# A change to a kernel

A Trainium2 kernel in raw Bass. Each change is traced through the code before it is run; then its result is given, and at the end why.

## The inputs

From the reference program:

~~~python
D_MODEL = 1024
BATCH = 1
SEQ = 256
DEPTH = 2
DEC_BATCH = 1
DEC_SEQ = 1024
PAST_LEN = 256
GRID_W = 64
N_HEADS = 16
HEAD_DIM = D_MODEL // N_HEADS
WIN_H = 8
WIN_W = 16
Q_BW = WIN_W
KEY_BW = 2 * WIN_W
CTX_QBLOCK = 128
D_FF = ((8 * D_MODEL // 3 + 255) // 256) * 256
N_BANDS = 16
PE_DIM = 1 + 2 * N_BANDS
FILT_W = 64
MOD_SHIFT = 0.05
DECAY_MIN = math.log(1e2) / 1.5
DECAY_MAX = math.log(1e2) / 0.3
N_HY = (DEPTH + 1) // 2
N_NA = DEPTH // 2
ALPHA = (2 * DEPTH) ** 0.25
BETA = (8 * DEPTH) ** -0.25
LN_EPS = 1e-5
kernel_name = "hyena_natten_deepnorm_dit_step"
_drawn_inputs = setup_inputs
def setup_inputs(seed: int = 0) -> dict:
    key = jax.random.key(seed)
    ks = iter(jax.random.split(key, 40))
    f32 = jnp.float32
    def nrm(shape, scale):
        return jax.random.normal(next(ks), shape, f32) * scale
    D = D_MODEL
    return {
        "x_prompt": nrm((BATCH, SEQ, D), 1.0),
        "x_sample": nrm((DEC_BATCH, DEC_SEQ, D), 1.0),
        "cache_k": nrm((DEC_BATCH, N_NA, N_HEADS, PAST_LEN, HEAD_DIM), 1.0),
        "cache_v": nrm((DEC_BATCH, N_NA, N_HEADS, PAST_LEN, HEAD_DIM), 1.0),
        "c": nrm((DEC_BATCH, D), 1.0),
        "c_ctx": nrm((D,), 1.0),
        "ada_w": nrm((DEPTH, D, 6 * D), 0.5 * D ** -0.5),
        "ada_b": nrm((DEPTH, 6 * D), 0.02),
        "ln1_g": 1.0 + nrm((DEPTH, D), 0.02),
        "ln1_b": nrm((DEPTH, D), 0.02),
        "ln2_g": 1.0 + nrm((DEPTH, D), 0.02),
        "ln2_b": nrm((DEPTH, D), 0.02),
        "ffn_w_in": nrm((DEPTH, D, 2 * D_FF), D ** -0.5),
        "ffn_w_out": nrm((DEPTH, D_FF, D), BETA * D_FF ** -0.5),
        "hy_w_in": nrm((N_HY, D, 3 * D), D ** -0.5),
        "hy_sconv_w": nrm((N_HY, 3, 3 * D), 3 ** -0.5),
        "hy_sconv_b": nrm((N_HY, 3 * D), 0.02),
        "hy_pe_w1": nrm((N_HY, PE_DIM, FILT_W), PE_DIM ** -0.5),
        "hy_pe_b1": nrm((N_HY, FILT_W), 0.02),
        "hy_pe_w2": nrm((N_HY, FILT_W, FILT_W), FILT_W ** -0.5),
        "hy_pe_b2": nrm((N_HY, FILT_W), 0.02),
        "hy_pe_w3": nrm((N_HY, FILT_W, 2 * D), FILT_W ** -0.5),
        "hy_sin_freq": 1.0 + nrm((N_HY, 2, FILT_W), 0.1),
        "hy_decay": jax.random.uniform(next(ks), (N_HY, 2 * D), f32, DECAY_MIN, DECAY_MAX),
        "hy_bias": nrm((N_HY, D), 1.0),
        "hy_w_out": nrm((N_HY, D, D), BETA * D ** -0.5),
        "na_w_qkv": nrm((N_NA, D, 3 * D), D ** -0.5),
        "na_rpb": nrm((N_NA, N_HEADS, 2 * WIN_H - 1, 2 * WIN_W - 1), 0.1),
        "na_w_out": nrm((N_NA, D, D), BETA * D ** -0.5),
    }
def setup_inputs(seed=0):
    import zlib
    import numpy as np
    out = dict(_drawn_inputs(seed))
    spreads = {}
    factors = {'cache_k': 8.0, 'cache_v': 7.547, 'na_rpb': 64.0}
    for name, (base, spread) in spreads.items():
        noise = np.random.default_rng([zlib.crc32(name.encode()), seed]).standard_normal(out[name].shape)
        drawn = base * np.exp(spread * noise) if base else spread * noise
        out[name] = __import__('jax').numpy.asarray(drawn.astype(out[name].dtype))
    for name, factor in factors.items():
        out[name] = (out[name] * factor).astype(out[name].dtype)
    return out
~~~

## The kernel

This version passes the check below. Parts that the changes do not touch are left out, as marked.

~~~python
import concourse.bass as bass
from concourse import mybir
from collections import namedtuple
from contextlib import ExitStack
import math
import numpy as np
F32 = mybir.dt.float32
F32R = mybir.dt.float32r
BF16 = mybir.dt.bfloat16
ALU = mybir.AluOpType
ACT = mybir.ActivationFunctionType
AX = mybir.AxisListType
D = 1024
KT = D // 128
LS, LP = 1024, 256
TOK = LS + LP
CHUNKS = ((0, 512), (512, 1024), (1024, TOK))
PARTS = ((0, LS), (LS, TOK))
DFF = 2816
FC = DFF // 256
NH, HD = 16, 64
# ... lines 22 to 29 left out
RPB_H, RPB_W = 23, 63
# ... lines 31 to 37 left out
def hyena_natten_step(nc, t):
    ctx = ExitStack()
    with ctx:
        names = [0]
        def sb(name, shape, dt=F32, where=ctx):
            names[0] += 1
            return where.enter_context(nc.sbuf_tensor(f"{name}_{names[0]}", shape, dt))
        def sem(name, where=ctx):
            names[0] += 1
            if where is ctx:
                return ctx.enter_context(nc.semaphore(f"{name}_{names[0]}"))
            handle = nc.alloc_semaphore(f"{name}_{names[0]}")
            stage_sems.append(handle)
            return handle
# ... lines 52 to 63 left out
        conv_p = par[:, 0:96].rearrange("p (t n) -> p t n", n=4)
# ... lines 65 to 82 left out
        x0_d = dram("x0_d", (KT, 128, TOK))
# ... lines 84 to 90 left out
        w_loaded = [sem("w_loaded0"), sem("w_loaded1")]
        w_hi, w_split, w_used = sem("w_hi"), sem("w_split"), sem("w_used")
        v_out = [sem("v_out0"), sem("v_out1")]
        def at(c, i=None, n=0):
            return c if i is None or n == 0 else i * n + c
        def load_entry(sp, c, src, i=None, n=0, width=1024):
            if c >= 2:
                sp.wait_ge(w_split, at(c - 1, i, n))
            sp.dma_start(raw[:, c % 2, 0:width], src).then_inc(w_loaded[c % 2], 16)
        def split_hi(act, c, i=None, n=0, width=1024, used=None):
            s = c % 2
            act.wait_ge(w_loaded[s], at(16 * (c // 2) + 16, i, 8 * n))
            if used is not None:
                act.wait_ge(w_used, used)
            elif c >= 2:
                act.wait_ge(w_used, at(c - 1, i, n))
            act.activation(wh[:, s, 0:width], raw[:, s, 0:width], ACT.Copy).then_inc(w_hi, 1)
# ... lines 108 to 112 left out
        def products(pe, c, blocks, chunks, start=True, stop=True):
            for c0, c1 in chunks:
                for b, (blk, xh, xl, out) in enumerate(blocks):
                    for term, (w, x) in enumerate(((wh, xh), (wh, xl), (wl, xh))):
                        last = pe.matmul(out[:, c0:c1], w[:, c % 2, blk * 128:blk * 128 + 128], x[:, c0:c1],
                                         start=start and b == 0 and term == 0,
                                         stop=stop and b == len(blocks) - 1 and term == 2)
            return last
# ... lines 121 to 124 left out
        def modulation(dve, done, layer, sc, sh, ln):
            m0 = layer * 48
            scale, shift = mod[:, m0 + sc * 8:m0 + sc * 8 + 8, :], mod[:, m0 + sh * 8:m0 + sh * 8 + 8, :]
            dve.tensor_scalar(aff[:, 0, :, :], scale, 1.0, None, ALU.add).then_inc(done, 1)
            dve.wait_ge(done, 1)
            if ln is None:
                dve.tensor_copy(aff[:, 1, :, :], shift).then_inc(done, 4)
            else:
                g = ln_p[:, ln, :].unsqueeze(2).to_broadcast([128, 8, 2])
                b = ln_p[:, ln + 1, :].unsqueeze(2).to_broadcast([128, 8, 2])
                dve.tensor_tensor(aff[:, 1, :, :], aff[:, 0, :, :], b, ALU.mult).then_inc(done, 1)
                dve.wait_ge(done, 2)
                dve.tensor_tensor(aff[:, 1, :, :], aff[:, 1, :, :], shift, ALU.add).then_inc(done, 1)
                dve.tensor_tensor(aff[:, 0, :, :], aff[:, 0, :, :], g, ALU.mult).then_inc(done, 1)
                dve.tensor_scalar(axs[:, :, :], ln_p[:, ln:ln + 2, :], ALPHA, None, ALU.mult).then_inc(done, 1)
            dve.wait_ge(done, 5)
        e0 = 0
        t_h, t_l = [x[:, :, :].rearrange("p k t -> p (k t)").rearrange("p (n d) -> p n d", n=10) for x in (a_h, a_l)]
        with stage() as st:
            ei = E_FILT
            base = (nc.sbuf_base + 31) // 32 * 32
            sb("arena_f", [128, 25600], F32, st)
            def place(name, at_byte, shape, dt=F32):
                return nc.alloc_sbuf_tensor_at(f"{name}_f", shape, dt, offset=at_byte).ap()
# ... lines 149 to 154 left out
            feats, arg, cyc, hd, hd2 = [place(n, base_a + 5120 * b, [p, TOK])
                                        for b, (n, p) in enumerate((("feats", PE_DIM), ("arg", 128), ("cyc", 128),
# ... lines 157 to 161 left out
            w3h, w3l = [[place(f"{n}{b}", gaps[2 * v + b], [128, 2, 256], F32R) for b in range(2)]
                        for v, n in enumerate(("w3_hi", "w3_lo"))]
# ... lines 164 to 174 left out
            za = place("za", REST, [128, TOK])
            zb = place("zb", REST + 5120, [128, TOK])
            cb = place("silu_c", REST + 10240, [128, 2, 1024])
            acc_a = place("ada_acc", REST + 18432, [128, 24, 2])
            tail = [place(f"t_tail{b}", base_a + 40960 * b, [128, 10, D]) for b in range(2)]
            awr = [tail[b][:, 0:8, 896:1024] for b in range(2)]
            junk = tail[0][:, 0:8, 768:896]
            pg = [st.enter_context(nc.psum_tensor(f"ps_in{g}", [128, 1536], F32)) for g in range(2)]
            pta = st.enter_context(nc.psum_tensor("ps_tr", [128, 1024], F32))
            pt, pa = pta[:, 0:512], pta[:, 512:1024]
            pe_ad = pg[1][:, 1024:1024 + 2 * E_PE]
            m_in, c_in, cv_in, ng_in, mlp_mm, arg_ok, dve_s, silc_ok, sin_ok, hs_hi, hs_ok, w3_hi, w3_ok, zero = [
                sem(n, st) for n in ("m_in", "c_in", "cv_in", "ng_in", "mlp_mm", "arg_ok", "dve_s", "silc_ok", "sin_ok", "hs_hi", "hs_ok",
                                     "w3_hi", "w3_ok", "zero")]
            er_in = [sem(f"er_in{b}", st) for b in range(2)]
            er_ok = sem("er_ok", st)
            f_w = [sem(f"f_w{b}", st) for b in range(2)]
            g_out = [sem(f"g_out{b}", st) for b in range(2)]
            ag_in = [sem(f"ag_in{b}", st) for b in range(E_PE)]
            x_in = [sem(f"x_in{k}", st) for k in range(KT)]
            dec_ok, pe_k, win_ok, ker_ok, pq_v, pq_p, ph_ok, pl_ok, dft, odd_ok, spec_ev, pe_c, mod_ok = [
                sem(n, st) for n in ("dec_ok", "pe_k", "win_ok", "ker_ok", "pq_v", "pq_p", "ph_ok", "pl_ok", "dft", "odd_ok",
                                 "spec_ev", "pe_c", "mod_ok")]
            coef, xh_ok, xm_ok, xl_p, xl_v = [sem(n, st) for n in ("coef", "xh_ok", "xm_ok", "xl_p", "xl_v")]
            z_ok, conv, cst, s_ok, fold, tr, th_ok, tl_ok, s_out, x0_out, a_in, cb_in, cb_ok, ad_ok = [
                sem(n, st) for n in ("z_ok", "conv", "cst", "s_ok", "fold", "tr", "th_ok", "tl_ok", "s_out", "x0_out",
                                 "a_in", "cb_in", "cb_ok", "ad_ok")]
# ... lines 202 to 207 stand in the diff
            def made_pq(eng, g):
                if g < PQ_DVE:
                    eng.wait_ge(pq_v, g + 1)
                else:
                    eng.wait_ge(pq_p, g + 1 - PQ_DVE)
            def bank(s):
                return pg[0][:, s % 3 * 512:s % 3 * 512 + 512]
            def gbank(g):
                return pg[1][:, g % 2 * 512:g % 2 * 512 + 512]
            def basis_part(j, hl):
                return bas[j // 5][:, j % 5, hl, :]
            def made_in(s):
                q, j = s // 10, s % 10
# ... lines 221 to 226 stand in the diff
                return xs[k // 4][:, k % 4, hl, :]
            def x_done(eng, k):
                eng.wait_ge((xl_p, xl_v)[k % 2], k // 2 + 1)
            X_AFTER = {1: (0,), 2: (1,), 4: (2,), 5: (3,), 7: (4,), 9: (5, 6, 7)}
            @block.sync
            def _(sp):
                for dst, src in ((feats[:, :], t["feats"]), (w1[:, :], t["pe_w1"]), (fcol[:, :], t["fcol"]),
                                 (w2[:, :], t["pe_w2"])):
                    sp.dma_start(dst, src).then_inc(m_in, 16)
# ... lines 236 to 257 left out
                for dst, src in ((par[:, :], t["par"]), (ident[:, :], t["ident"])):
                    sp.dma_start(dst, src).then_inc(c_in, 16)
                load_entry(sp, 2, wsrc(2))
                load_entry(sp, 3, wsrc(3))
                for s in range(40):
# ... lines 263 to 282 left out
                    sp.wait_ge(spec_ev, 1 + s + 1)
                    a = j // 2
                    for side, tile in enumerate((a, 4 + (a ^ 1)) if j < 8 else (8, 9)):
# ... lines 286 to 288 left out
                    if s == 28:
                        sp.wait_ge(er_ok, 2 * (16 - E_PE))
                        load_entry(sp, ei, wsrc(ei))
                        load_entry(sp, ei + 1, wsrc(ei + 1))
                for b in range(2):
                    sp.wait_ge(g_out[b], 640)
                sp.sem_inc(x0_out, 1)
# ... lines 296 to 301 left out
                load_ada(1)
                for i in range(4):
                    for cc in range(2):
# ... lines 305 to 323 stand in the diff
                pool.memset(eps[:, :], EPS)
                def basis_lo(j):
                    w = basis_width(j)
# ... lines 327 to 333 left out
                def pq_make(g):
# ... lines 335 to 338 left out
                    pool.tensor_tensor(pq[:, g % 2, 0, :], win[:, g % 2, 0, :], win[:, g % 2, 1, :], ALU.add)
# ... lines 340 to 383 left out
            def _(act):
# ... lines 385 to 399 left out
                def window(g):
                    if g >= 2:
                        made_pq(act, g - 2)
                    act.activation(win[:, g % 2, :, :], dec[:, g // 10 % 2, :, :], ACT.Exp,
                                   scale=negt[:, g % 10:g % 10 + 1]).then_inc(win_ok, 1)
# ... lines 405 to 411 left out
                def odd_half(s):
                    act.wait_ge(dft, s + 1)
                    if s >= 2:
                        act.wait_ge(spec_ev, 1 + s - 1)
                    act.activation(odd[s % 2], bank(s)[:, 256:512], ACT.Copy).then_inc(odd_ok, 1)
                def x_high(k):
# ... lines 418 to 422 left out
                    for p, (p0, p1) in enumerate(PARTS):
                        ins = act.activation(xk(k, 0)[:, p0:p1], xr[k // 4][:, k % 4, 1, p0:p1], ACT.Identity,
                                             scale=aff[:, 0, k, p:p + 1], bias=aff[:, 1, k, p:p + 1])
                    ins.then_inc(xh_ok, 1)
# ... lines 427 to 455 left out
                for s in range(40):
# ... lines 457 to 469 left out
                    if q == 3 and j < 2:
                        split_hi(act, ei + j)
# ... lines 472 to 475 left out
                def high(i, cc, r):
                    b0, b1, src = TR[r]
                    act.wait_ge(tr, 1 + i * 6 + (3 * cc + r + 1))
                    act.activation(t_h[:, b0:b1, slice(i * 256 + 128 * cc, i * 256 + 128 * cc + 128)],
                                   src[:, 0:128 * (b1 - b0)].rearrange("p (b c) -> p b c", c=128),
                                   ACT.Copy).then_inc(th_ok, 1)
                for i in range(4):
# ... lines 483 to 492 stand in the diff
                                dst = za
                            elif role == 1:
                                act.wait_ge(x0_out, 1 + i * 32 + 16 * cc)
                                dst = zb
                            else:
                                act.wait_ge(s_out, i * 32 + (16 * cc + 16))
# ... lines 499 to 507 stand in the diff
                def phase(layer, h):
                    n, p = 2 * layer + h, (FILT, 128)[layer]
                    c0, c1 = HALVES[h]
# ... lines 511 to 514 left out
                    dve.tensor_scalar(a, ps_mlp[h][0:p, 0:640], fcol[0:p, layer:layer + 1],
                                      fcol[0:p, layer + 2:layer + 3], ALU.add, ALU.mult).then_inc(dve_s, 1)
                    dve.wait_ge(dve_s, 5 * n + 1)
                    dve.tensor_scalar(c, a, 1.0 / (2 * math.pi), MAGIC, ALU.mult, ALU.add).then_inc(dve_s, 1)
# ... lines 519 to 521 left out
                    dve.scalar_tensor_tensor(a, c, -TWO_PI_HI, a, ALU.mult, ALU.add).then_inc(dve_s, 1)
                    dve.wait_ge(dve_s, 5 * n + 4)
                    dve.scalar_tensor_tensor(a, c, -TWO_PI_LO, a, ALU.mult, ALU.add).then_inc(dve_s, 1)
# ... lines 525 to 529 left out
                dve.sem_inc(spec_ev, 1)
                dve.sem_inc(conv, 1)
                dve.sem_inc(tl_ok, 1)
                def generate(g):
# ... lines 534 to 536 left out
                    if g % 10 in (0, 8):
                        dve.scalar_tensor_tensor(ker, ker, 0.05, gbank(g), ALU.add, ALU.mult).then_inc(zero, 1)
                        dve.wait_ge(zero, g // 10 * 2 + g % 10 // 8 + 1)
                        dve.memset(win[0:1, g % 2, 1, :], 0.0).then_inc(ker_ok, 1)
                    else:
                        dve.scalar_tensor_tensor(ker, ker, 0.05, gbank(g), ALU.add, ALU.mult).then_inc(ker_ok, 1)
# ... lines 543 to 550 left out
                def early_row(n):
# ... lines 552 to 558 left out
                    dve.tensor_tensor_reduce(out=pta[:, :], in0=raw[:, r % 2, :], in1=cb[:, q, :], scale=1.0, scalar=0.0,
                                             op0=ALU.mult, op1=ALU.add, accum_out=acc_e[:, r, q:q + 1]).then_inc(er_ok, 1)
                def combine(s):
# ... lines 562 to 567 left out
                    if j % 2 == 0:
                        ins = dve.tensor_tensor(gout[:, s % 2, 1, :], even, odd[s % 2], ALU.subtract)
                    else:
                        ins = dve.scalar_tensor_tensor(gout[:, s % 2, 1, :], even, -1.0, odd[s % 2], ALU.mult, ALU.add)
                    ins.then_inc(spec_ev, 1)
                def x_low(k):
                    dve.wait_ge(xh_ok, k + 1)
                    r = xr[k // 4][:, k % 4, 1, :]
                    for p, (p0, p1) in enumerate(PARTS):
                        ins = dve.tensor_scalar(r[:, p0:p1], r[:, p0:p1], aff[:, 0, k, p:p + 1], aff[:, 1, k, p:p + 1],
                                                ALU.mult, ALU.add)
                    ins.then_inc(xm_ok, 1)
                    if k % 2:
                        dve.wait_ge(xm_ok, k + 1)
                        dve.tensor_tensor(xk(k, 1), r, xk(k, 0).bitcast(F32), ALU.subtract).then_inc(xl_v, 1)
                for g in range(10):
                    generate(g)
                for s in range(40):
# ... lines 586 to 590 left out
                    if s == ROWS_AT[-1] + 1:
# ... lines 592 to 596 left out
                        dve.tensor_tensor(mod[:, E_PE:16, :], acc_e[:, :, :],
                                          adab[:, E_PE:16].unsqueeze(2).to_broadcast([128, 16 - E_PE, 2]),
                                          ALU.add).then_inc(mod_ok, 1)
# ... lines 600 to 605 left out
                def low(i, cc, r):
                    b0, b1, src = TR[r]
                    dve.wait_ge(th_ok, i * 6 + (3 * cc + r + 1))
                    cs = slice(i * 256 + 128 * cc, i * 256 + 128 * cc + 128)
                    dve.tensor_tensor(t_l[:, b0:b1, cs], src[:, 0:128 * (b1 - b0)].rearrange("p (b c) -> p b c", c=128),
                                      t_h[:, b0:b1, cs].bitcast(F32), ALU.subtract).then_inc(tl_ok, 1)
                def ada_rows(tiles):
                    for n in tiles:
# ... lines 614 to 616 left out
                        for q in range(2):
                            if n or q:
                                dve.wait_ge(ad_ok, 2 * n + q)
                            dve.tensor_tensor_reduce(out=junk, in0=awr[n % 2], in1=cb[:, q, :].rearrange("p (a k) -> p a k", k=128),
                                                     scale=1.0, scalar=0.0, op0=ALU.mult, op1=ALU.add,
                                                     accum_out=acc_a[:, n, q:q + 1]).then_inc(ad_ok, 1)
                for i in range(4):
# ... lines 624 to 633 stand in the diff
                                ins = dve.scalar_tensor_tensor(z[:, p0 + 1:p1], src[:, p0:p1 - 1], w[:, 0, 0:1],
                                                               z[:, p0 + 1:p1], ALU.mult, ALU.add)
                            ins.then_inc(cst, 1)
                            dve.wait_ge(cst, i * 6 + (j + 1))
                            for n, (p0, p1) in enumerate(PARTS):
                                ins = dve.scalar_tensor_tensor(z[:, p0:p1 - 1], src[:, p0 + 1:p1], w[:, 0, 2:3],
                                                               z[:, p0:p1 - 1], ALU.mult, ALU.add)
                            ins.then_inc(conv, 1)
                            if role == 1:
                                dve.wait_ge(conv, 1 + i * 6 + (j + 1))
                                dve.tensor_tensor(zb[:, :], zb[:, :], za[:, :], ALU.mult).then_inc(s_ok, 1)
                                dve.wait_ge(s_ok, i * 2 + (cc + 1))
                                for p0, p1 in PARTS:
                                    h = (p1 - p0) // 2
                                    back = zb[:, p1 - 1:p0 + h - 1:-1]
                                    dve.tensor_tensor(za[:, p0:p0 + h], zb[:, p0:p0 + h], back, ALU.add)
                                    ins = dve.tensor_tensor(za[:, p0 + h:p1], zb[:, p0:p0 + h], back, ALU.subtract)
# ... lines 651 to 657 stand in the diff
                            dve.wait_ge(ad_ok, 48)
                            dve.tensor_tensor(mod[:, 16:40, :], acc_a[:, :, :],
                                              adab[:, 16:40].unsqueeze(2).to_broadcast([128, 24, 2]), ALU.add)
            @block.tensor
            def _(pe):
# ... lines 663 to 695 left out
                def transform(s):
# ... lines 697 to 703 left out
                    if s >= 3:
                        pe.wait_ge(spec_ev, 1 + s - 2)
# ... lines 706 to 708 left out
                    for side in range(2):
                        for k in range(ntaps):
                            blk = (side * ntaps + k) * 128
                            for term, (w, x) in enumerate(((wh_j, ph), (wh_j, pl), (wl_j, ph))):
# ... lines 713 to 727 left out
                    early_part(2 + g // 2, g % 2)
                for s in range(40):
                    for g in made_in(s):
# ... lines 731 to 737 stand in the diff
                    for b in range(b0, b1):
# ... lines 739 to 769 stand in the diff
        with stage() as st:
            base = (nc.sbuf_base + 31) // 32 * 32
            sb("arena_c", [128, 25600], F32, st)
            def place(name, at_byte, shape, dt=F32):
                return nc.alloc_sbuf_tensor_at(f"{name}_c", shape, dt, offset=base + at_byte).ap()
# ... lines 775 to 781 left out
            yt = place("yt", 94208, [128, TOK])
            an = place("anti", 99328, [128, 512])
            yc = nc.alloc_sbuf_tensor_at("y_ctx", [128, 4, 1024], F32, offset=base_a + 8192).ap()
# ... lines 785 to 791 stand in the diff
            x2_l = [nc.alloc_sbuf_tensor_at(f"w2_lo{j}", [128, 1024], F32R, offset=base_a + (75776, 0)[j]).ap() for j in range(2)]
            c_mm, ch_ok, cl_ok, l67_ok, y67_in, h67_ok = [
                sem(n, st) for n in ("c_mm", "ch_ok", "cl_ok", "l67_ok", "y67_in", "h67_ok")]
            g_in, y_out = [sem("g_in0", st), sem("g_in1", st)], [sem("y_out0", st), sem("y_out1", st)]
            pr_ok, y_ok, p_mm = sem("pr_ok", st), sem("y_ok", st), sem("p_mm", st)
            b_in, bh_ok, bl_ok, sx_in, an_ok, yp_ok, ya, yb2, g_ok, ah_ok, al_ok = [
                sem(n, st) for n in ("b_in", "bh_ok", "bl_ok", "sx_in", "an_ok", "yp_ok", "ya", "yb", "g_ok", "ah_ok", "al_ok")]
            sx_in = [sx_in, sem("sx_in1", st)]
            block = st.enter_context(nc.Block())
# ... lines 801 to 815 left out
            def _(sp):
                def load_y(n):
# ... lines 818 to 822 left out
                    src = y_d[n % 2, 0:w // 128, :, n // 2 * 128:n // 2 * 128 + 128].rearrange("f p n -> p f n")
                    sp.dma_start(raw[:, c % 2, 0:w].rearrange("p (f n) -> p f n", n=128), src).then_inc(w_loaded[c % 2], 16)
                def load_inverse(n):
                    if n:
                        sp.wait_ge(bl_ok, n)
                    src = t["inv"][n // 2, :, 1024 * (n % 2):1024 * (n % 2) + 1024] if n < 8 else t["inv_p"]
                    sp.dma_start(ist[:, :], src).then_inc(b_in, 16)
# ... lines 830 to 835 stand in the diff
                            sp.wait_ge(y_out[hf], 32 * 6)
                        load_y(0)
                        load_y(1)
# ... lines 839 to 854 left out
                for c in range(8):
# ... lines 856 to 858 left out
                    sp.dma_start(sx[:, c % 2, TOK:2 * TOK], x0_d[c, :, :]).then_inc(sx_in[c % 2], 16)
# ... lines 860 to 863 left out
            def _(pool):
                def add(f, hf):
# ... lines 866 to 875 left out
                add(8, 0)
                split_lo(pool, e0 + 1, width=768)
                add(8, 1)
                add(9, 0)
                add(9, 1)
# ... lines 881 to 885 left out
            def _(act):
# ... lines 887 to 893 left out
                def inverse_high(f):
                    act.wait_ge(b_in, 16 * f + 16)
                    act.activation(piece(ib_h, f), raw_piece(), ACT.Copy).then_inc(bh_ok, 1)
# ... lines 897 to 902 stand in the diff
                load_spectrum(8, 0)
                load_spectrum(8, 1)
                split_hi(act, e0, width=768)
                load_spectrum(9, 0)
                split_hi(act, e0 + 1, width=768)
# ... lines 908 to 916 left out
                for c in range(8):
# ... lines 918 to 923 left out
                    if c >= 2:
                        split_hi(act, e0 + 2 * c + 3)
                    if c:
                        act.wait_ge(al_ok, c)
                    else:
                        split_hi(act, e0 + 4, used=e0 + 1)
                        split_hi(act, e0 + 5, used=e0 + 2)
                        act.wait_ge(c_mm, 1)
                    act.activation(yt[:, LS:TOK], pc[:, 256 * c:256 * c + 256], ACT.Copy).then_inc(yp_ok, 1)
                    if 1 <= c < 7:
                        split_hi(act, e0 + 2 * c + 4)
                    act.wait_ge(g_ok, c + 1)
# ... lines 936 to 941 stand in the diff
                    else:
                        dve.wait_ge(w_used, ef0 + min(f, 8) + 1)
                    for hf in range(2):
                        c0, c1 = hf * 512, hf * 512 + 512
                        p, m = pf[f % 2][:, c0:c1], pf[f % 2][:, 1024 + c0:1024 + c1]
# ... lines 947 to 952 left out
                        dve.tensor_tensor(y[0], p, gsl[:, hf, 0, :], ALU.mult)
                        dve.tensor_tensor(pr[:, hf, 0, :], m, gsl[:, hf, 1, :], ALU.mult)
                        dve.tensor_tensor(y[1], m, gsl[:, hf, 0, :], ALU.mult)
                        dve.tensor_tensor(pr[:, hf, 1, :], p, gsl[:, hf, 1, :], ALU.mult).then_inc(pr_ok, 1)
# ... lines 957 to 969 left out
                for c in range(8):
# ... lines 971 to 975 left out
                    dve.tensor_tensor(yt[:, 0:512], pi[c % 2][0], an[:, :], ALU.add)
# ... lines 977 to 980 left out
                    dve.scalar_tensor_tensor(yt[:, :], sx[:, c % 2, 0:TOK], hb_p[:, c:c + 1],
                                             yt[:, :], ALU.mult, ALU.add).then_inc(yb2, 1)
                    dve.wait_ge(yb2, c + 1)
                    dve.tensor_tensor(yt[:, :], yt[:, :], sx[:, c % 2, TOK:2 * TOK], ALU.mult).then_inc(g_ok, 1)
                    dve.wait_ge(g_ok, c + 1)
                    dve.wait_ge(ah_ok, c + 1)
                    dve.tensor_tensor(a_l[:, c, :], yt[:, :], a_h[:, c, :].bitcast(F32), ALU.subtract).then_inc(al_ok, 1)
            @block.tensor
# ... lines 989 to 994 stand in the diff
                        for pm in range(2):
                            first = 4 * ((pm + f) % 2)
                            last = products(pe, ef0 + f, [
                                (4 * pm + k, t_h[:, first + k, :], t_l[:, first + k, :],
                                 pf[f % 2][:, pm * 1024:pm * 1024 + 1024]) for k in range(4)], ((0, 512), (512, 1024)))
                    else:
                        for ab in range(2):
                            if ab:
                                pe.wait_ge(pr_ok, 16)
                            for pm in range(2):
                                last = products(pe, ef0 + 8, [
                                    (4 * ab + 2 * pm + k, t_h[:, 8 + k, :], t_l[:, 8 + k, :],
                                     pf[ab][:, pm * 1024:pm * 1024 + 1024]) for k in range(2)], ((0, 512), (512, 1024)))
# ... lines 1008 to 1010 left out
                def second(j):
                    for f in range(8):
                        u = 2 * f + (f + j) % 2
                        blk = slice(128 * f, 128 * f + 128)
                        for term, (w, x) in enumerate(((x2_h[:, j, :], ib_h), (x2_h[:, j, :], ib_l), (x2_l[j], ib_h))):
# ... lines 1016 to 1039 left out
                for c in range(1, 8):
                    for j in range(2):
# ... lines 1042 to 1048 left out
                        if c == 1 and j == 1:
                            pe.wait_ge(bl_ok, 9)
                            pe.wait_ge(pr_ok, 20)
                            pe.wait_ge(cl_ok, 4)
                            for n in range(8):
                                last = context(n)
                            last.then_inc(c_mm, 1)
        e0 += E_INV
        wsh = E_INV
        NORM = namedtuple("NORM", "units ends prod acc sq s2_ok s1_ok stat cst sd rc dg bc xc xn hi xm_ok lo")
        ORDER = (2, 0, 1)
        shared = []
        def first_att(place):
# ... lines 1062 to 1074 left out
        def load_bias(sp, bias, pair, hh, done):
            for r in range(8):
                table = t["rpb"][pair * 2 + hh, :]
                src = bass.AP(table.tensor, table.offset + ((r + 1) * RPB_W - 15), [[1, 16], [1, 16 * RPB_W]])
                sp.dma_start(bias[16 * r:16 * r + 16, hh, :, :].rearrange("p a b -> p (a b)"), src).then_inc(done, 16)
        def qkv_parts(st, e0, place, pg, px, n2, y_out):
# ... lines 1081 to 1085 left out
            c_in, z_out = [[sem(f"{n}{j}", st) for j in range(2)] for n in ("c_in", "z_out")]
            ch_ok, cl_ok, c_out, zf_ok, zh_ok, zl_ok, v_mm, vh_ok, vl_ok, vf_ok = [
                sem(n, st) for n in ("ch_ok", "cl_ok", "c_out", "zf_ok", "zh_ok", "zl_ok", "v_mm", "vh_ok", "vl_ok", "vf_ok")]
            q_e, k_e, b_e, ms_in, ms_ok = [sem(n, st) for n in ("q_e", "k_e", "b_e", "ms_in", "ms_ok")]
# ... lines 1090 to 1094 left out
            def qkv_sp(sp):
                def cache_in(n):
                    if n < 2:
                        src = t["cache_kt"][8 * n:8 * n + 8, :, :].rearrange("(a h) d k -> (h d) a k", h=2)
                        dst = zf[:, n, 0:1024].rearrange("p (a k) -> p a k", k=256)
                    else:
                        src = t["cache_v"][4 * n - 8:4 * n - 4, :, :, :].rearrange("a k b d -> k a (b d)")
                        dst = zf[:, n - 2, 0:1024].rearrange("p (a k) -> p a k", k=256)
                    sp.dma_start(dst, src).then_inc(c_in[n % 2], 16)
# ... lines 1104 to 1146 left out
                q0, k0, mask, bias = att
# ... lines 1148 to 1184 left out
            def qkv_act(act):
# ... lines 1186 to 1191 left out
                def tile(i, j, kind):
# ... lines 1193 to 1199 left out
                    act.activation(zf[:, j, :], pg[j][:, 0:TOK], ACT.Copy,
                                   scale=1.0 if kind else -HD ** -0.5).then_inc(zf_ok, 1)
# ... lines 1202 to 1268 left out
            def qkv_pe(pe):
# ... lines 1270 to 1284 left out
                with pe.Fori(0, 7) as i:
                    for j in range(2):
                        pe.wait_ge(w_split, i * 2 + (e0 + j + 3))
                        pe.wait_ge(zf_ok, i * 2 + (j + 1))
                        products(pe, e0 + j, [(k, a_h[:, k, :], a_l[:, k, :], pg[j]) for k in range(KT)],
                                 CHUNKS).then_inc(w_used, 1)
# ... lines 1291 to 1306 left out
        def stage_rest(layer, e0):
# ... lines 1308 to 1310 left out
            with stage() as st:
# ... lines 1312 to 1314 left out
                def place(name, at_byte, shape, dt=F32):
                    return nc.alloc_sbuf_tensor_at(f"{name}_l{layer}", shape, dt, offset=base + at_byte).ap()
# ... lines 1317 to 1337 left out
                pg = [st.enter_context(nc.psum_tensor(f"ps_r{layer}{g}", [128, 1536], F32)) for g in range(2)]
                px = st.enter_context(nc.psum_tensor(f"ps_x{layer}", [128, 1024], F32))
                x_in = [sem(f"x_in{k}", st) for k in range(KT)]
                xs_ok, coef1, coef2, xa_ok, y_out = [sem(n, st) for n in ("xs_ok", "coef1", "coef2", "xa_ok", "y_out")]
                silu, gated, hh_ok, hl_ok, out_mm, out_ok = [
                    sem(n, st) for n in ("silu", "gated", "hh_ok", "hl_ok", "out_mm", "out_ok")]
                hl_e, stat_e = sem("hl_e", st), sem("stat_e", st)
                cb_in, cb_ok, aw_in, ad_ok, aw_in2, ad_ok2, md_ok, md_r = [
                    sem(n, st) for n in ("cb_in", "cb_ok", "aw_in", "ad_ok", "aw_in2", "ad_ok2", "md_ok", "md_r")]
# ... lines 1347 to 1356 left out
                def chunk(ln, ci):
# ... lines 1358 to 1380 left out
                def _(sp):
                    src = t["x"] if layer == 0 else x_d
# ... lines 1383 to 1442 left out
                def _(pe):
                    def stat(ln, ci):
# ... lines 1445 to 1453 left out
                        for v, s in enumerate((s1, s2)):
                            for n in range(tiles):
                                o = 512 + 2 * (v * tiles + n)
                                ins = pe.matmul(small[:, o:o + 2], s[:, c0 + 128 * n:c0 + 128 * n + 128], meanw[:, 0:2],
# ... lines 1458 to 1580 left out
                def _(act):
# ... lines 1582 to 1594 left out
                    def modulate(ln, ci, ks):
                        c0, c1 = CHUNKS[chunk(ln, ci)]
                        p = int(c0 >= LS)
                        for k in ks:
                            q = 8 * ci + k
                            act.wait_ge(ln.xn, q + 1)
                            act.activation(a_h[:, k, c0:c1], xt[:, k, c0:c1], ACT.Identity,
                                           scale=aff[:, 0, k, p:p + 1], bias=aff[:, 1, k, p:p + 1]).then_inc(ln.hi, 1)
                            if q >= 2:
                                act.wait_ge(ln.lo, q - 1)
                            act.activation((xm if ln is n1 else xm_e)[:, q % 2, 0:c1 - c0], xt[:, k, c0:c1], ACT.Identity,
                                           scale=aff[:, 0, k, p:p + 1], bias=aff[:, 1, k, p:p + 1]).then_inc(ln.xm_ok, 1)
                    def final(ci, ks):
                        c0, c1 = CHUNKS[order2[ci]]
                        for k in ks:
                            act.wait_ge(n2.xn, 8 * ci + k + 1)
                            act.activation(xt[:, k, c0:c1], xt[:, k, c0:c1], ACT.Identity, scale=ln_p[:, 4 * layer + 2, k:k + 1],
                                           bias=ln_p[:, 4 * layer + 3, k:k + 1]).then_inc(xa_ok, 1)
                    for k in range(KT):
# ... lines 1614 to 1616 left out
                        else:
                            act.activation(xt[:, k, :], xt[:, k, :], ACT.Identity, scale=axs[:, 0, k:k + 1],
                                           bias=axs[:, 1, k:k + 1]).then_inc(xs_ok, 1)
# ... lines 1620 to 1651 left out
                    def step_in(i, e, r):
                        for k in range(2):
# ... lines 1654 to 1667 left out
                            if r is None:
                                for n in range(4 * k, 4 * k + 4):
                                    act.activation(xt[:, n, :], xt[:, n, :], ACT.Identity, scale=axs[:, 0, n:n + 1],
                                                   bias=axs[:, 1, n:n + 1]).then_inc(xa_ok, 1)
# ... lines 1672 to 1702 left out
                def _(pool):
# ... lines 1704 to 1713 left out
                    def low(ln, ci, ks):
                        c0, c1 = CHUNKS[chunk(ln, ci)]
                        for k in ks:
                            q = 8 * ci + k
                            pool.wait_ge(ln.hi, q + 1)
                            pool.wait_ge(ln.xm_ok, q + 1)
                            pool.tensor_tensor(a_l[:, k, c0:c1], (xm if ln is n1 else xm_e)[:, q % 2, 0:c1 - c0], a_h[:, k, c0:c1].bitcast(F32),
                                               ALU.subtract).then_inc(ln.lo, 1)
# ... lines 1722 to 1778 left out
                def _(dve):
# ... lines 1780 to 1909 left out
                    def step_out(i, e, r):
# ... lines 1911 to 1914 left out
                        for m in range(8):
# ... lines 1916 to 1919 left out
                            gate = mod[:, layer * 48 + G2 * 8 + m, :]
                            dve.wait_ge(out_ok, at(8 + 8 * i + m - 7, r, 16))
                            for p, (p0, p1) in enumerate(PARTS):
                                ins = dve.scalar_tensor_tensor(xt[:, m, p0:p1], pg[m % 2][:, p0:p1], gate[:, p:p + 1],
# ... lines 1924 to 1953 left out
        with stage() as st:
# ... lines 1955 to 1958 left out
            def place(name, at_byte, shape, dt=F32):
                return nc.alloc_sbuf_tensor_at(names_of(name), shape, dt, offset=base + at_byte).ap()
# ... lines 1961 to 1966 left out
            q0, k0, mask, bias = shared[0]
# ... lines 1968 to 1976 left out
            bm_ok, turn, turn_v = [sem(n, st) for n in ("bm_ok", "turn", "turn_v")]
# ... lines 1978 to 2061 left out
            def _(pe):
# ... lines 2063 to 2082 left out
                def turn(dst, u, b):
                    return pe.transpose(dst, pb[:, u % U % 4, 128 * b:128 * b + 128], ident[:, :])
# ... lines 2085 to 2293 left out
    conv = np.concatenate([g["hy_sconv_w"][0], g["hy_sconv_b"]], 0).reshape(4, 3, 8, 128)[:, [1, 2, 0]]
    conv = conv.transpose(3, 2, 1, 0).reshape(128, 96)
# ... lines 2296 to 2401 left out
~~~

## The check

Each version is built for the chip and then run in the instruction-level simulator with its race detector on. The run must end, and the outputs must be finite and agree with the reference within bounds. A version can fail by a data race, a semaphore race, a deadlock, NaN or inf, wrong values, a read of memory that it has not written, or a refusal by the build. The simulator fills memory that was never written with NaN and refuses most reads of bytes that still belong to an earlier tile.

## Change 1, to the kernel above

~~~diff
--- before.py
+++ after.py
@@ -202,6 +202,9 @@
             a_in = [a_in, sem("a_in1", st)]
             block = st.enter_context(nc.Block())
             TR = ((0, 4, pt), (4, 8, pa), (8, 10, pt))
+            LAST = (3, 1)
+            def before(i, cc):
+                return (i, 0) if cc else (i - 1, 1)
             HALVES = ((0, 640), (640, TOK))
             ps_mlp = (pg[0], pta)
             ROWS_AT = range(9, 9 + 2 * (16 - E_PE))
@@ -221,6 +224,8 @@
                 if q == 3 or j > 7:
                     return ()
                 return range(10 * q + 10 if j == 0 else 10 * q + j + 12, 10 * q + j + 13)
+            def pin(j):
+                return pg[(j + 1) % 2]
             def basis_width(j):
                 return 1024 if j < 8 else 256
             def xk(k, hl):
@@ -305,19 +310,20 @@
                         for role in range(3):
                             j = 3 * cc + role
                             load_entry(sp, ei + 2 + j, wsrc(i * 6 + (ei + 2 + j)), i, 6)
-                            if i < 3 and role == 0:
+                            if i < 3 and role == 1:
                                 load_ada(8 * i + 4 * cc + 2)
                                 load_ada(8 * i + 4 * cc + 3)
                             if role == 2:
                                 sp.wait_ge(s_ok, i * 2 + (cc + 1))
                                 sp.dma_start(s_d[i * 2 + cc, :, :], zb[:, :]).then_inc(s_out, 16)
-                        sp.wait_ge(conv, 1 + i * 6 + (3 * cc + 3))
-                        sp.dma_start(x0_d[i * 2 + cc, :, :], zb[:, :]).then_inc(x0_out, 16)
+                        if (i, cc) != LAST:
+                            sp.wait_ge(conv, 1 + i * 6 + (3 * cc + 3))
+                            sp.dma_start(x0_d[i * 2 + cc, :, :], zb[:, :]).then_inc(x0_out, 16)
                         if 8 * i + 4 * cc + 4 < 24:
                             load_ada(8 * i + 4 * cc + 4)
                             load_ada(8 * i + 4 * cc + 5)
                 sp.wait_ge(s_out, 128)
-                sp.wait_ge(x0_out, 1 + 128)
+                sp.wait_ge(x0_out, 1 + 112)
             @block.gpsimd
             def _(pool):
                 pool.memset(meanw[:, :], 1.0 / D)
@@ -483,10 +489,14 @@
                     for cc in range(2):
                         for role in range(3):
                             j = 3 * cc + role
-                            if role == 2:
-                                high(i, cc, 0)
-                                high(i, cc, 1)
-                            split_hi(act, ei + 2 + j, i, 6)
+                            if role == 0 and i + cc:
+                                for r in range(3):
+                                    high(*before(i, cc), r)
+                            if role == 2 and (i, cc) == LAST:
+                                for r in range(3):
+                                    high(i, cc, r)
+                                split_hi(act, ei + 2 + j, i, 6)
+                                break
                             act.wait_ge(w_used, i * 6 + (ei + j + 1))
                             if role == 0:
                                 act.wait_ge(tr, 1 + i * 6 + 3 * cc)
@@ -499,9 +509,9 @@
                                 act.wait_ge(fold, i * 2 + (cc + 1))
                                 dst = zb
                             tile = conv_p[:, i * 6 + j:i * 6 + j + 1, :]
-                            act.activation(dst[:, :], pg[j % 2][:, 0:TOK], ACT.Identity,
+                            act.activation(dst[:, :], pin(j)[:, 0:TOK], ACT.Identity,
                                            scale=tile[:, 0, 1:2], bias=tile[:, 0, 3:4]).then_inc(z_ok, 1)
-                        high(i, cc, 2)
+                            split_hi(act, ei + 2 + j, i, 6)
             @block.vector
             def _(dve):
                 dve.wait_ge(m_in, 64)
@@ -624,10 +634,14 @@
                     for cc in range(2):
                         for role in range(3):
                             j = 3 * cc + role
-                            if role == 2:
-                                low(i, cc, 0)
-                                low(i, cc, 1)
-                            z, src = (za, zb, zb)[role], pg[j % 2]
+                            if role == 0 and i + cc:
+                                for r in range(3):
+                                    low(*before(i, cc), r)
+                            if role == 2 and (i, cc) == LAST:
+                                for r in range(3):
+                                    low(i, cc, r)
+                                break
+                            z, src = (za, zb, zb)[role], pin(j)
                             w = conv_p[:, i * 6 + j:i * 6 + j + 1, :]
                             dve.wait_ge(z_ok, i * 6 + (j + 1))
                             for n, (p0, p1) in enumerate(PARTS):
@@ -651,7 +665,6 @@
                                 ins.then_inc(fold, 1)
                             if i < 3 and role == 0:
                                 ada_rows(range(8 * i + 4 * cc, 8 * i + 4 * cc + 2))
-                        low(i, cc, 2)
                         if i < 3:
                             ada_rows(range(8 * i + 4 * cc + 2, 8 * i + 4 * cc + 4))
                         if i == 3 and cc == 0:
@@ -731,7 +744,6 @@
                         taps(g)
                     transform(s)
                 pe.sem_inc(tr, 1)
-                pe.wait_ge(spec_ev, 41)
                 pe.wait_ge(mod_ok, 1)
                 def transposes(r):
                     b0, b1, dst = TR[r]
@@ -739,31 +751,41 @@
                         last = pe.transpose(dst[:, (b - b0) * 128:(b - b0) * 128 + 128], za[:, b * 128:b * 128 + 128],
                                             ident[:, :])
                     last.then_inc(tr, 1)
+                def turn(i, cc, n):
+                    if n == 1:
+                        pe.wait_ge(fold, i * 2 + (cc + 1))
+                        pe.wait_ge(tl_ok, 1 + i * 6 + 3 * cc)
+                        transposes(0)
+                        transposes(1)
+                    else:
+                        pe.wait_ge(tl_ok, 1 + i * 6 + (3 * cc + 1))
+                        transposes(2)
                 for i in range(4):
                     for cc in range(2):
                         for role in range(3):
                             j = 3 * cc + role
                             pe.wait_ge(w_split, i * 6 + (ei + j + 1))
+                            if i == 0 and j == 1:
+                                pe.wait_ge(spec_ev, 41)
                             if i * 6 + j >= 2:
                                 pe.wait_ge(conv, 1 + i * 6 + (j - 1))
                             if i == 0 and j == 0:
                                 for k in range(KT):
                                     x_done(pe, k)
-                                    last = products(pe, ei + j, [(k, xk(k, 0), xk(k, 1), pg[j % 2])], CHUNKS,
+                                    last = products(pe, ei + j, [(k, xk(k, 0), xk(k, 1), pin(j))], CHUNKS,
                                                     k == 0, k == KT - 1)
                             else:
-                                for chunk in CHUNKS:
+                                for n, chunk in enumerate(CHUNKS):
+                                    if role == 0 and n:
+                                        turn(*before(i, cc), n)
+                                    if role == 2 and n == 2 and (i, cc) == LAST:
+                                        turn(i, cc, 1)
                                     for k in range(KT):
-                                        if role == 2 and chunk is CHUNKS[2] and k == 3:
-                                            pe.wait_ge(fold, i * 2 + (cc + 1))
-                                            pe.wait_ge(tl_ok, 1 + i * 6 + 3 * cc)
-                                            transposes(0)
-                                            transposes(1)
-                                        last = products(pe, ei + j, [(k, xk(k, 0), xk(k, 1), pg[j % 2])], (chunk,),
+                                        if role == 2 and n == 2 and k == 6 and (i, cc) == LAST:
+                                            turn(i, cc, 2)
+                                        last = products(pe, ei + j, [(k, xk(k, 0), xk(k, 1), pin(j))], (chunk,),
                                                         k == 0, k == KT - 1)
                             last.then_inc(w_used, 1)
-                        pe.wait_ge(tl_ok, 1 + i * 6 + (3 * cc + 1))
-                        transposes(2)
         e0 = E_FILT + E_IN
         ef0, e0 = e0, e0 + E_FWD
         w0 = e0
@@ -785,7 +807,9 @@
             yc_l = nc.alloc_sbuf_tensor_at("y_ctx_lo", [128, 4, 1024], F32R, offset=base_a + 24576).ap()
             yc_h = nc.alloc_sbuf_tensor_at("y_ctx_hi", [128, 4, 1024], F32R, offset=base_a + 49152).ap()
             y67 = nc.alloc_sbuf_tensor_at("y_raw67", [128, 2, 256], F32, offset=base_a + 65536).ap()
-            pf = [st.enter_context(nc.psum_tensor(f"ps_fw{g}", [128, 2048], F32)) for g in range(2)]
+            pf = [st.enter_context(nc.psum_tensor(f"ps_fw{g}", [128, 2048], F32)) for g in range(2)][::-1]
+            gate = place("x0_gate", 26624, [128, TOK])
+            z_ok, cst, conv, x0_out = [sem(n, st) for n in ("z_ok", "cst", "conv", "x0_out")]
             pi = [[pf[0][:, 512 * g + 1024 * j:512 * g + 1024 * j + 512] for j in range(2)] for g in range(2)]
             pc = pf[1]
             x2_h = nc.alloc_sbuf_tensor_at("w2_hi", [128, 2, 1024], F32R, offset=base_a + 67584).ap()
@@ -830,6 +854,8 @@
                 load_inverse(0)
                 load_entry(sp, ef0 + 2, wsrc(ef0 + 2))
                 load_entry(sp, ef0 + 3, wsrc(ef0 + 3))
+                sp.wait_ge(conv, 1)
+                sp.dma_start(x0_d[7, :, :], gate[:, :]).then_inc(x0_out, 16)
                 for f in range(8):
                     if f == 7:
                         for hf in range(2):
@@ -897,6 +923,11 @@
                 for f in range(8):
                     load_spectrum(f, 0)
                     load_spectrum(f, 1)
+                    if f == 0:
+                        act.activation(gate[:, :], pf[1][:, 0:TOK], ACT.Identity, scale=conv_p[:, 23, 1:2],
+                                       bias=conv_p[:, 23, 3:4]).then_inc(z_ok, 1)
+                    if f == 6:
+                        act.wait_ge(x0_out, 16)
                     if f < 7:
                         split_hi(act, ef0 + 2 + f)
                     inverse_high(f)
@@ -936,6 +967,16 @@
                     act.activation(a_h[:, c, :], yt[:, :], ACT.Copy).then_inc(ah_ok, 1)
             @block.vector
             def _(dve):
+                dve.wait_ge(z_ok, 1)
+                for p0, p1 in PARTS:
+                    ins = dve.scalar_tensor_tensor(gate[:, p0 + 1:p1], pf[1][:, p0:p1 - 1], conv_p[:, 23, 0:1],
+                                                   gate[:, p0 + 1:p1], ALU.mult, ALU.add)
+                ins.then_inc(cst, 1)
+                dve.wait_ge(cst, 1)
+                for p0, p1 in PARTS:
+                    ins = dve.scalar_tensor_tensor(gate[:, p0:p1 - 1], pf[1][:, p0 + 1:p1], conv_p[:, 23, 2:3],
+                                                   gate[:, p0:p1 - 1], ALU.mult, ALU.add)
+                ins.then_inc(conv, 1)
                 for f in range(10):
                     if f == 8:
                         dve.wait_ge(p_mm, 1)
@@ -989,6 +1030,8 @@
             def _(pe):
                 for f in range(9):
                     pe.wait_ge(w_split, ef0 + f + 1)
+                    if f == 1:
+                        pe.wait_ge(conv, 1)
                     if f >= 2:
                         pe.wait_ge(pr_ok, 2 * f - 2)
                     if f < 8:
~~~

### Trace

1. Hunks in order.
 - Helpers `LAST = (3, 1)`, `before`, and `pin(j) = pg[(j + 1) % 2]`.
 - SP: `load_ada` moves from role 0 to role 1; the last x0 store is dropped; the final wait becomes `1 + 112`.
 - ACT: `high` moves to the next group's start, `split_hi` goes after the activation, and tile 23's activation is dropped.
 - DVE: `low` moves likewise, and tile 23's convolution is dropped.
 - PE: the `spec_ev` 41 wait moves from before all tiles to tile 1; transposes go into `turn`.
 - Next stage: `pf` is reversed; `gate` sits at byte 26624; four semaphores are new; SP stores `x0_d[7]`; ACT and DVE compute the gate; PE waits for `conv` at f = 1.

2. Tile numbers are t = 6i + j, and t and j have the same parity. Tile 0 writes `pg[1]`, tile 1 `pg[0]`, tile 23 (j = 5) `pg[0]`. `pe.wait_ge(conv, 1 + i * 6 + (j - 1))` is conv >= t. Conv starts at 1, so this means tiles 0 to t-2 are convolved, and t-2 owns the same half of `pg`. Tile 2 waits for 2, tile 12 for 12, tile 23 for 23. Conv ends at 24 once tile 23 is skipped, enough for every wait.

3. Can tile 0 overwrite live data in `pg[1]`? Its first two banks are `gbank`, read by `generate`, and the third holds `pe_ad`. All generated columns must reach `pq` before the q = 3 transforms, which precede tile 0 on PE. The modulation reads come before `aff`, and `x_done` waits for inputs made from `aff`. Banks 0 to 2 of the spectral `bank(s)` are in `pg[0]`; tile 1 waits for spec_ev 41 before writing there. PSUM use closes.

4. Can ACT now write `za` before the last `combine` is over? ACT waits for w_used >= ei + 1, hence tile 0, hence `x_done(7)`, hence `xl_v` = 4. `X_AFTER` puts k = 7 at j = 9, which is s = 39. Where `x_low(7)` stands relative to `combine(39)`, and what shares `REST`, are in omitted lines. `zb` still waits for `x0_out`, raised by SP only after both `g_out` reach 640. Nothing printed shows an overlap of `za` with an operand of `combine`. This stays a residual risk.

5. Transposes for group g = 2i + cc, first trip. In tile 3, before chunk 1, PE runs `turn(0, 0, 1)`: fold >= 1, tl_ok >= 1, transposes 0 and 1 into `pt` and `pa`; tr goes from 1 to 3. ACT `high(0,0,0)` waits for tr 2, `high(0,0,1)` for 3. DVE `low(0,0,0)` raises tl_ok to 2. Before chunk 2, PE waits for tl_ok >= 2 and transposes block 2 into `pt`; tr = 4 releases the third `high`. Is `pt` free? The third turn follows low 0, which follows high 0. Yes.

6. A middle group, (2,0): `before` gives (1,1). PE needs fold >= 4 and tl_ok >= 10, then tl_ok >= 11. Nine earlier lows plus one give 10, and low(1,1,0) gives 11. ACT rewrites `za` only after tr >= 1 + 12 = 13, which is 12 transpose increments plus one. No transpose can still be reading `za`.

7. Last group. In tile 23 PE calls `turn(3,1,1)` before chunk 2: fold >= 8, tl_ok >= 22. Twenty-one lows plus one give 22, all done at role 0 of that group. At k = 6, `turn(3,1,2)` needs tl_ok >= 23, met by low(3,1,0). ACT runs high 0, 1, 2 before its final `split_hi`, so it is not stuck on w_used = ei + 24 while PE needs the highs. The open accumulation group is in the third bank of `pg[0]`; transposes go to `ps_tr`. A transpose clears only its own bank's bits, by the Trainium skill on PSUM, so the sum survives.

8. Deadlock between groups? PE in tile 3 needs low(0,0,0), which DVE issues after `ada_rows(2..3)`. SP loads these at role 1, with `load_ada` free to wait only for rows 0 and 1, done at the end of DVE role 0. SP's next loads come after the group's x0 store, which needs tile 2's conv. No such dependency returns to tile 3's transposes. `split_hi(ei + 2 + t)` needs w_used >= ei + t + 1, for t up to 22 the value ACT already awaited. Entry ei + 3 is split after tile 1, in time for tile 3. No cycle.

9. Do delayed highs collide with `awr` or `junk`, both views of the tail columns? Columns 768:896 belong to (3,0), now written in group (3,1); 896:1024 to (3,1). All ada rows finish at i = 2, and DVE passes ad_ok 48 in (3,0). Both are free by then.

10. x0_out counts 1 + 7 * 16 = 113 = `1 + 112`. ACT role 1 of (3,1) waits for 1 + 96 + 16 = 113, met by the seventh store. The final `s_out` count stays eight stores, 128.

11. Does tile 23 survive the stage change? `ps_in0`, `ps_in1`, `ps_tr` take 3 + 3 + 2 banks, the full eight, with `pg[0]` in banks 0 to 2. The new tensors take 4 + 4; `ps_fw0` holds banks 0 to 3 and after `[::-1]` is `pf[1]`. So `pf[1][:, 0:TOK]` is tile 23's sum. The name is new, but the bytes were written by matmuls; these are raw address allocations, as with the `a_h` views. The old block's end separates the PE writes from the ACT read.

12. Who writes `pf[1]` next? PE f = 0 writes `pf[0]`, banks 4 to 7. At f = 1 it waits for conv >= 1, raised after both DVE tap passes. DVE began after z_ok, so the ACT read is over too. The cst wait separates the passes over `gate`. The operands are legal: ACT and DVE both read fp32 PSUM, DVE with only one PSUM tensor input. `conv_p[:, 23, ...]` is 3 * 6 + 5, the scalar set of the skipped tile, and both `PARTS` edges are treated as before.

13. `gate` covers bytes 26624 to 31744. Its region's other names are in omitted lines. ACT waits for x0_out 16 before `split_hi` and `inverse_high(6)`, a point consistent with late inverse pieces (4096 bytes each) sharing those bytes. A low piece for f >= 6 follows its high piece and inherits the wait. SP issues the store after conv 1; its preceding `load_entry` waits concern entries split without help from the gate, so f = 6 cannot hang.

14. Is the later read of `x0_d[7]` ordered after that store? It is the c = 7 load, for a two-slot `sx`. The exact wait is omitted, but reuse of slot 1 needs the earlier c = 5 gating, which depends on inverse products and so on ACT having passed x0_out 16. The DMA's full semaphore count means landed data. The chain is transitive and closes in the printed parts.

15. Weighing: counts balance, the moved transposes keep every buffer guard, and the carried PSUM sum lies in the right banks. The riskiest new access is the ACT read of `pf[1][:, 0:TOK]`; it is closed by the bank layout and, against later writes, by `pe.wait_ge(conv, 1)`. Residual doubt lies in the hidden placements of `za` and `gate`. The forecast is a pass.

Verdict before the run: it passes the check (chance of passing: 78 in 100).

### Result

The version read memory that it had not written, or went out of bounds.

~~~text
RuntimeError: Attempt to read data for psum tensor ps_fw0 (id: 4) accessed memory that's potentially conflicting with
  - ps_in0 (line 182, 
~~~

## Trying a fix

The message, cut after "line 182,", names `ps_fw0` as the tensor read and `ps_in0` as the conflicting one. Tile 23 has j = 5, so `pin(5)` is `pg[0]`, written as `ps_in0`. The next stage allocates `ps_fw0` over the same banks; `[::-1]` makes it `pf[1]`. The ACT read of `pf[1][:, 0:TOK]` comes before any matmul writes through that name, so the bytes still belong to `ps_in0`. The carry across the two `psum_tensor` allocations set this off; both DVE tap passes share it. A repair can give writer and readers one tensor, alive over both stages. Reading through `pg[0]` would use a handle whose allocation has ended, so one eight-bank tensor, cut into the same bank ranges, is chosen.

~~~diff
--- before.py
+++ after.py
@@ -180,6 +180,8 @@
             awr = [tail[b][:, 0:8, 896:1024] for b in range(2)]
             junk = tail[0][:, 0:8, 768:896]
-            pg = [st.enter_context(nc.psum_tensor(f"ps_in{g}", [128, 1536], F32)) for g in range(2)]
-            pta = st.enter_context(nc.psum_tensor("ps_tr", [128, 1024], F32))
+            ps_span = ExitStack()
+            ps_both = ps_span.enter_context(nc.psum_tensor("ps_both", [128, 4096], F32))
+            pg = [ps_both[:, 1536 * g:1536 * g + 1536] for g in range(2)]
+            pta = ps_both[:, 3072:4096]
             pt, pa = pta[:, 0:512], pta[:, 512:1024]
             pe_ad = pg[1][:, 1024:1024 + 2 * E_PE]
@@ -808,5 +810,5 @@
             yc_h = nc.alloc_sbuf_tensor_at("y_ctx_hi", [128, 4, 1024], F32R, offset=base_a + 49152).ap()
             y67 = nc.alloc_sbuf_tensor_at("y_raw67", [128, 2, 256], F32, offset=base_a + 65536).ap()
-            pf = [st.enter_context(nc.psum_tensor(f"ps_fw{g}", [128, 2048], F32)) for g in range(2)][::-1]
+            pf = [ps_both[:, 2048:4096], ps_both[:, 0:2048]]
             gate = place("x0_gate", 26624, [128, TOK])
             z_ok, cst, conv, x0_out = [sem(n, st) for n in ("z_ok", "cst", "conv", "x0_out")]
@@ -1097,4 +1099,5 @@
                                 last = context(n)
                             last.then_inc(c_mm, 1)
+        ps_span.close()
         e0 += E_INV
         wsh = E_INV
~~~

Tile 23 is now written and read through `ps_both`, so no foreign owner remains. The ranges 1536 + 1536 + 1024 fill the same eight banks, and `pf[1]` still starts at column 0; `ps_span.close()` frees them before later stages allocate. Risks are omitted lines that need a tensor handle where a slice now stands, and a fault behind this stop, above all the hidden neighbours of `gate` or the order of the `x0_d[7]` load. These leave a moderate doubt. Chance of passing: 77 in 100.

The patched version passed the check.

The run confirms that one tensor serving both stages removes the refusal; it was not run on a chip. The lines that place the neighbours of `gate` and those just before the `x0_d` load are left out, so for these two points the passed check is the only support. If the allocator packed the earlier tensors in order, addresses, instructions and waits are as before: the program does the same, and the patch only quiets the check by declaring the ownership. No part of the change is given up.

## Why change 1 failed

The rule that decides the case is the check's own: most reads through a new tensor of bytes that still belong to an earlier one are refused, this one included, even if the bytes are the intended ones. Before the change, tile 23's tap passes read the sum in the front stage, through the same `pg` tensor that its matmuls wrote, and the next stage's matmuls wrote `pf` before anything read it.

On a chip, the Trainium skill's PSUM page says data persists until overwritten, so the failing version would likely read the right sum. That is not run.

The trace in hindsight. Step 11 went wrong. It found the exact access and then closed it with "The name is new, but the bytes were written by matmuls; these are raw address allocations, as with the `a_h` views." That assumed that ownership follows the address, against the check's own text. The comparison is false too: `t_h, t_l` are rearranged views of the tensors `a_h, a_l`, so they keep their owner, while `pf` came from new `nc.psum_tensor` allocations entered on the next stage's `st`. 

Step 15 then named this access the riskiest and closed it "by the bank layout", which answers where the bytes are and not whose they are. Step 14 says that the exact wait is omitted and then that the chain "closes in the printed parts"; the second does not follow, since the wait before the c = 7 load is not printed. Step 2's "enough for every wait" holds for the printed waits: the largest in that stage is DVE's `1 + i * 6 + (j + 1)` at tile 22, conv >= 24, which the final value 24 just meets, and PE's largest is 23.

To carry over. When a change carries an on-chip result across a stage boundary, check that the write and the read go through the same allocation or views of it. Under this simulator, for most reads, equal addresses under a newly allocated tensor do not make the earlier tensor's data readable.
